# A change to a kernel

A Trainium2 kernel in Tile. Each change is traced through the code before it is run; then its result is given, and at the end why.

## The inputs

From the reference program:

~~~python
D_MODEL = 2048
BATCH = 1
SEQ = 256
DEPTH = 2
CHUNK = 64
EXPAND = 2
D_INNER = EXPAND * D_MODEL
HEAD_DIM = 128
N_HEADS = D_INNER // HEAD_DIM
N_LEFT_CHUNKS = 8
BAND = (N_LEFT_CHUNKS + 1) * CHUNK
REL_CLIP = 256
N_REL = 2 * REL_CLIP + 1
Q_BLOCK = 128
N_A_LAYERS = DEPTH // 2
N_B_LAYERS = DEPTH - N_A_LAYERS
EPS = 1e-6
NEG_INF = -1e30
kernel_name = "yoco_chunked_relbias_forgetting_attn"
_drawn_inputs = setup_inputs
def setup_inputs(seed: int = 0) -> dict:
    key = jax.random.key(seed)
    ks = jax.random.split(key, 16)
    f32 = jnp.float32
    d_scale = D_MODEL ** -0.5
    out_scale = 0.5 * D_INNER ** -0.5
    x = jax.random.normal(ks[0], (BATCH, SEQ, D_MODEL), f32)
    a_norm = 1.0 + 0.02 * jax.random.normal(ks[1], (N_A_LAYERS, D_MODEL), f32)
    a_w_in = d_scale * jax.random.normal(ks[2], (N_A_LAYERS, D_MODEL, 4 * D_INNER), f32)
    a_rel_bias = 0.1 * jax.random.normal(ks[3], (N_A_LAYERS, N_HEADS, N_REL), f32)
    a_w_out = out_scale * jax.random.normal(ks[4], (N_A_LAYERS, D_INNER, D_MODEL), f32)
    kv_norm = 1.0 + 0.02 * jax.random.normal(ks[5], (D_MODEL,), f32)
    kv_w = d_scale * jax.random.normal(ks[6], (D_MODEL, 2 * D_INNER), f32)
    f_w = d_scale * jax.random.normal(ks[7], (D_MODEL, N_HEADS), f32)
    f_b = jnp.linspace(1.0, 5.0, N_HEADS, dtype=f32) + 0.1 * jax.random.normal(ks[8], (N_HEADS,), f32)
    b_norm = 1.0 + 0.02 * jax.random.normal(ks[9], (N_B_LAYERS, D_MODEL), f32)
    b_w_in = d_scale * jax.random.normal(ks[10], (N_B_LAYERS, D_MODEL, 2 * D_INNER), f32)
    b_w_out = out_scale * jax.random.normal(ks[11], (N_B_LAYERS, D_INNER, D_MODEL), f32)
    final_norm = 1.0 + 0.02 * jax.random.normal(ks[12], (D_MODEL,), f32)
    return {"x": x, "a_norm": a_norm, "a_w_in": a_w_in, "a_rel_bias": a_rel_bias,
            "a_w_out": a_w_out, "kv_norm": kv_norm, "kv_w": kv_w, "f_w": f_w,
            "f_b": f_b, "b_norm": b_norm, "b_w_in": b_w_in, "b_w_out": b_w_out,
            "final_norm": final_norm}
def setup_inputs(seed=0):
    import zlib
    import numpy as np
    out = dict(_drawn_inputs(seed))
    spreads = {}
    factors = {'a_norm': 8.0,
     'a_rel_bias': 8.0,
     'kv_norm': 8.0,
     'f_w': 2.932,
     'b_norm': 8.0,
     'final_norm': 2.903}
    for name, (base, spread) in spreads.items():
        noise = np.random.default_rng([zlib.crc32(name.encode()), seed]).standard_normal(out[name].shape)
        drawn = base * np.exp(spread * noise) if base else spread * noise
        out[name] = __import__('jax').numpy.asarray(drawn.astype(out[name].dtype))
    for name, factor in factors.items():
        out[name] = (out[name] * factor).astype(out[name].dtype)
    return out
~~~

## The kernel

This version passes the check below.

~~~python
import numpy as np
from contextlib import ExitStack
import concourse.bass as bass
import concourse.tile as tile
from concourse import mybir
from concourse.masks import make_identity
from concourse._compat import with_exitstack
F32 = mybir.dt.float32
F32R = mybir.dt.float32r
AF = mybir.ActivationFunctionType
OP = mybir.AluOpType
AX = mybir.AxisListType
P = 128
S = 256
NT = S // P
D = 2048
DI = 4096
H = 32
DH = 128
CHUNK = 64
REL = 256
NREL = 2 * REL + 1
EPS = 1e-6
NEG = -1e30
SCALE = DH ** -0.5
KD = D // P
KI = DI // P
HG = 2
NG = H // HG
GC = HG * DH
UN = 512
KB = 2
SQ = 32
RAW = 3
LB = 4
DEPTH = 2
LATE = 8
KEPT = 5
BIG = 8
TERMS = 8
QK_STEPS = {0: 1, 1: 1, 2: 1, 3: 1, 4: 1, 5: 1, 6: 1, 7: 1}
PV_STEPS = {0: 2, 1: 1, 2: 1, 3: 1, 4: 1, 5: 1, 6: 1}
B1_STEPS = {0: 2, 1: 1, 2: 1, 3: 1, 4: 1, 5: 1, 6: 1, 7: 1}
B2_STEPS = {0: 2, 1: 1, 3: 1, 4: 1, 5: 1, 6: 1}
BO_STEPS = {i: 2 if i < 4 else 1 for i in range(16)}
def r32(ap):
    return ap.bitcast(F32)
@with_exitstack
def trunk(ctx, tc, x, a_norm, a_w_in, a_rel, a_w_out, kv_norm, kv_w, f_w, f_b,
          b_norm, b_w_in, b_w_out, final_norm, out):
    nc = tc.nc
    pe, act, dve, pool, sp = nc.tensor, nc.scalar, nc.vector, nc.gpsimd, nc.sync
    const = ctx.enter_context(tc.tile_pool(name="const", bufs=1))
    big = ctx.enter_context(tc.tile_pool(name="big", bufs=16))
    stream = ctx.enter_context(tc.tile_pool(name="stream", bufs=3))
    att = ctx.enter_context(tc.tile_pool(name="att", bufs=1))
    small = ctx.enter_context(tc.tile_pool(name="small", bufs=2))
    ps_acc = ctx.enter_context(tc.tile_pool(name="ps_acc", bufs=4, space=bass.MemoryType.PSUM))
    ps_at = ctx.enter_context(tc.tile_pool(name="ps_at", bufs=4, space=bass.MemoryType.PSUM))
    dram = ctx.enter_context(tc.tile_pool(name="dram", bufs=1, space=bass.MemoryType.DRAM))
    def bank(name):
        return ps_at.tile([P, 512], F32, name=name, tag="at")
    def big_tile(shape, dt, name):
        return big.tile(shape, dt, name=name, tag="big")
    xf = x.rearrange("b (t p) d -> p (b t) d", p=P)
    of = out.rearrange("b (t p) d -> p (b t) d", p=P)
    ident = const.tile([P, P], F32, name="ident")
    make_identity(nc, ident)
    gain = const.tile([P, 3 * KD], F32, name="gain")
    warm = const.tile([P, 1], F32, name="warm")
    pool.memset(warm, 0.0)
    act.activation(warm, warm, AF.Exp)
    def load_gains(norms, k0, eng):
        n = len(norms) * KD
        grow = small.tile([2 * KD, P], F32, name=f"grow{k0}", tag="grow", bufs=1)
        for i, g in enumerate(norms):
            eng.dma_start(out=grow[i * KD:(i + 1) * KD, :], in_=g.rearrange("(k p) -> k p", p=P))
        ps = bank(f"gain_ps{k0}")
        pe.transpose(ps[:, :n], grow[:n], ident[:n, :n])
        return dve.tensor_copy(gain[:, k0:k0 + n], ps[:, :n])
    gain_a = load_gains([a_norm], 0, act)
    GA, GKV, GB = 0, KD, 2 * KD
    def rstd_of(ssq, name):
        v = small.tile([P, NT], F32, name=f"v_{name}", tag="rs_v")
        dve.tensor_scalar(v, ssq, 1.0 / D, EPS, op0=OP.mult, op1=OP.add)
        sd = small.tile([P, NT], F32, name=f"sd_{name}", tag="rs_sd")
        act.activation(sd, v, AF.Sqrt)
        y = small.tile([P, NT], F32, name=f"y_{name}", tag="rs_y")
        dve.reciprocal(y, sd)
        r = const.tile([P, NT], F32, name=f"rstd_{name}")
        e = small.tile([P, NT], F32, name=f"e_{name}", tag="rs_e")
        dve.tensor_mul(e, y, y)
        dve.tensor_mul(e, e, v)
        dve.tensor_scalar(e, e, -0.5, 1.5, op0=OP.mult, op1=OP.add)
        dve.tensor_mul(r, y, e)
        hr = const.tile([P, NT], F32, name=f"half_{name}")
        dve.tensor_scalar(hr, r, 0.5, None, op0=OP.mult)
        return r, hr
    class Stat:
        def __init__(self, name, n):
            self.hi = [big_tile([P, BIG, S], F32R, name=f"{name}h{i}") for i in range(n // BIG)]
            self.lo = [big_tile([P, BIG, S], F32R, name=f"{name}l{i}") for i in range(n // BIG)]
        def h(self, k):
            return self.hi[k // BIG][:, k % BIG, :]
        def l(self, k):
            return self.lo[k // BIG][:, k % BIG, :]
    def advance(side, n=1):
        if side is not None:
            for _ in range(n):
                next(side, None)
    def finish(side):
        advance(side, 99)
    made = []
    def split_x(dst, src_ps, k, g0):
        hi, lo = dst.h(k), dst.l(k)
        gk = gain[:, g0 + k:g0 + k + 1]
        made.append(act.activation(hi, src_ps, AF.Copy, scale=gk))
        dve.scalar_tensor_tensor(lo, src_ps, gk, r32(hi), op0=OP.mult, op1=OP.subtract)
    def x_to_T(src, k0, outs):
        banks = []
        for c in range(0, 4, 2):
            ps = bank(f"xT_{k0 + c}")
            for i in range(2):
                for t in range(NT):
                    pe.transpose(ps[:, i * S + t * P:i * S + (t + 1) * P],
                                 src[t][:, (c + i) * P:(c + i + 1) * P], ident)
            banks.append(ps)
        for c in range(4):
            for dst, g0 in outs:
                split_x(dst, banks[c // 2][:, c % 2 * S:(c % 2 + 1) * S], k0 + c, g0)
            yield
    done = []
    def mm3(acc, lhs, k, t, hi, lo, nk):
        ts = slice(t * P, (t + 1) * P)
        pe.matmul(acc[t], lhs.h(k)[:, ts], hi, start=k == 0, stop=False)
        pe.matmul(acc[t], lhs.h(k)[:, ts], lo, start=False, stop=False)
        done.append(pe.matmul(acc[t], lhs.l(k)[:, ts], hi, start=False, stop=k == nk - 1))
    class Feed:
        def __init__(self, specs):
            self.todo = ((spec, b) for spec in specs for b in range(spec["nk"] // KB))
            self.ready = []
            self.his, self.splits = [], []
        def load(self, spec, b):
            first = spec["name"] == "aqk0" and b < LB // KB
            n = KB if first else LB
            if b % (LB // KB) == 0:
                self.raw = stream.tile([P, LB, UN], F32, name=f"{spec['name']}_raw{b}", tag="raw", bufs=RAW)
            r0 = b * KB % LB
            if first or r0 == 0:
                width = UN // len(spec["segs"])
                wr = spec["w"].rearrange("(k p) c -> p k c", p=P)
                for i, c in enumerate(spec["segs"]):
                    sp.dma_start(out=self.raw[:, r0:r0 + n, i * width:(i + 1) * width],
                                 in_=wr[:, b * KB:b * KB + n, c:c + width])
            return self.raw[:, r0:r0 + KB]
        def begin(self):
            spec, b = next(self.todo, (None, 0))
            return spec and (spec, b, self.load(spec, b))
        def prepare(self, begun=None):
            begun = begun or self.begin()
            if not begun:
                return
            spec, b, raw = begun
            nm, h = spec["name"], b - (spec["nk"] // KB - spec["late"])
            if 0 <= h < spec["kept"]:
                both = big_tile([P, 2, KB, UN], F32R, f"{nm}_keep{b}")
                hi, lo = both[:, 0], both[:, 1]
            else:
                hi = stream.tile([P, KB, UN], F32R, name=f"{nm}_hi{b}", tag="hi")
                lo = stream.tile([P, KB, UN], F32R, name=f"{nm}_lo{b}", tag="lo")
            self.his.append(act.activation(hi, raw, AF.Copy))
            self.splits.append(dve.tensor_sub(lo, raw, r32(hi)))
            self.ready.append((hi, lo))
        def fill(self):
            while len(self.ready) <= DEPTH:
                n = len(self.ready)
                self.prepare()
                if len(self.ready) == n:
                    break
        def get(self):
            self.fill()
            return self.ready.pop(0)
    def spec(name, w, segs, nk, late=0, kept=0):
        return dict(name=name, w=w, segs=segs, nk=nk, late=late, kept=kept)
    specs = []
    for g in range(NG):
        specs.append(spec(f"aqk{g}", a_w_in, [g * GC, DI + g * GC], KD))
        specs.append(spec(f"avg{g}", a_w_in, [2 * DI + g * GC, 3 * DI + g * GC], KD))
    for u in range(4):
        specs.append(spec(f"ao{u}", a_w_out, [u * UN], KI))
    for g in range(NG):
        specs.append(spec(f"bkv{g}", kv_w, [g * GC, DI + g * GC], KD))
        specs.append(spec(f"bqg{g}", b_w_in, [g * GC, DI + g * GC], KD))
    for u in range(4):
        last = u == 3
        specs.append(spec(f"bo{u}", b_w_out, [u * UN], KI, LATE if last else 0, KEPT if last else 0))
    feed = Feed(specs)
    order = iter(specs)
    def unit(lhs):
        sp_ = next(order)
        nk, nb = sp_["nk"], sp_["nk"] // KB
        acc = [ps_acc.tile([P, UN], F32, name=f"{sp_['name']}_acc{t}", tag="acc") for t in range(NT)]
        held = []
        for b in range(nb):
            hi, lo = feed.get()
            hold = b >= nb - sp_["late"]
            if hold:
                held.append((b, hi, lo))
            for j in range(KB):
                for t in range(1 if hold else NT):
                    mm3(acc, lhs, b * KB + j, t, hi[:, j], lo[:, j], nk)
            yield acc
        for b, hi, lo in held:
            for j in range(KB):
                mm3(acc, lhs, b * KB + j, 1, hi[:, j], lo[:, j], nk)
    def flip(dst, src, i):
        for j in range(P // SQ):
            dve.transpose(dst[j * SQ:(j + 1) * SQ, ..., i * SQ:(i + 1) * SQ],
                          src[i * SQ:(i + 1) * SQ, ..., j * SQ:(j + 1) * SQ])
    def evac_scaled(acc, c0, c1, rs, dst):
        for t in range(NT):
            act.activation(dst[:, t], acc[t][:, c0:c1], AF.Copy, scale=rs[:, t:t + 1])
    def split(src, tag):
        hi = att.tile(list(src.shape), F32R, name=f"{tag}h", tag=f"{tag}h")
        act.activation(hi, src, AF.Copy)
        lo = att.tile(list(src.shape), F32R, name=f"{tag}l", tag=f"{tag}l")
        dve.tensor_sub(lo, src, r32(hi))
        return hi, lo
    def dot3(out_, a, b, stop=True):
        pe.matmul(out_, a[0], b[0], start=True, stop=False)
        pe.matmul(out_, a[0], b[1], start=False, stop=False)
        pe.matmul(out_, a[1], b[0], start=False, stop=stop)
    def attention(g, bias1, bias0, qkT, vg, half, ocat):
        kh, kl = split(qkT[:, HG:], "wide")
        qh, ql = split(qkT[:, :HG, P:], "q1")
        yield
        s1p = bank("s1p")[:, :].rearrange("p (i s) -> p i s", i=HG)
        s0p = bank("s0p")[:, :HG * P].rearrange("p (i s) -> p i s", i=HG)
        for i in range(HG):
            dot3(s1p[:, i], (qh[:, i], ql[:, i]), (kh[:, i], kl[:, i]))
        for i in range(HG):
            pe.matmul(s0p[:, i], qkT[:, i, :P], qkT[:, HG + i, :P], start=True, stop=True)
        s = att.tile([P, HG, 1 + NT, P], F32, name="s", tag="s")
        sv = s.rearrange("p i c k -> p i (c k)")
        nm = small.tile([P, NT, HG], F32, name="nm")
        sm = small.tile([P, NT, HG], F32, name="sm")
        for t, sp_, s_, bias in ((1, s1p, sv[:, :, P:], bias1), (0, s0p, sv[:, :, :P], bias0)):
            dve.scalar_tensor_tensor(s_, sp_, SCALE, bias, op0=OP.mult, op1=OP.add)
            dve.tensor_reduce(nm[:, t], s_, axis=AX.X, op=OP.max, negate=True)
            for i in range(HG):
                act.activation(s_[:, i], s_[:, i], AF.Exp, bias=nm[:, t, i:i + 1],
                               accum_out=sm[:, t, i:i + 1])
            yield
        pT = att.tile([P, HG, 1 + NT, P], F32, name="pT")
        for b in range(P // SQ):
            flip(pT, s, b)
            yield
        ph, pl = split(pT[:, :, :NT].rearrange("p i c q -> p i (c q)"), "wide")
        c = small.tile([P, NT, HG], F32, name="csc")
        dve.reciprocal(c, sm)
        dve.tensor_mul(c, c, half[:, :, None].to_broadcast([P, NT, HG]))
        (vh, vl, v1), gs = vg()
        for t in range(NT):
            for i in range(HG):
                cols = slice(i * DH, (i + 1) * DH)
                act.activation(gs[:, t, cols], gs[:, t, cols], AF.Copy, scale=c[:, t, i:i + 1])
        yield
        gT = att.tile([P, HG, NT, P], F32, name="gT", tag="s")
        gsv, gTv = gs.rearrange("p t (i d) -> p t i d", d=DH), gT.rearrange("p i t q -> p t i q")
        for b in range(P // SQ):
            flip(gTv, gsv, b)
            if b % 2:
                yield
        op = bank("op").rearrange("p (i s) -> p i s", i=HG)
        for i in range(HG):
            cols = slice(i * DH, (i + 1) * DH)
            dot3(op[:, i], (vh[:, cols], vl[:, cols]), (ph[:, i], pl[:, i]), False)
            pe.matmul(op[:, i, P:], v1[:, cols], pT[:, i, NT], start=False, stop=True)
        yield
        oT = att.tile([P, HG, S], F32, name="oT", tag="pT")
        dve.tensor_mul(oT, op, gT.rearrange("p i t q -> p i (t q)"))
        h0 = g * HG
        hi = ocat.hi[h0 // BIG][:, h0 % BIG:h0 % BIG + HG, :]
        lo = ocat.lo[h0 // BIG][:, h0 % BIG:h0 % BIG + HG, :]
        act.activation(hi, oT, AF.Copy)
        dve.tensor_sub(lo, oT, r32(hi))
        yield
    def v_split(acc, c0, rs):
        hi = att.tile([P, GC], F32R, name="vh")
        lo = att.tile([P, GC], F32R, name="vl")
        v1 = att.tile([P, GC], F32, name="v1")
        src = acc[0][:, c0:c0 + GC]
        act.activation(hi, src, AF.Copy, scale=rs[:, 0:1])
        dve.scalar_tensor_tensor(lo, src, rs[:, 0:1], r32(hi), op0=OP.mult, op1=OP.subtract)
        act.activation(v1, acc[1][:, c0:c0 + GC], AF.Copy, scale=rs[:, 1:2])
        return hi, lo, v1
    def flip_rows(qkT, rows_, c0, c1):
        dst = qkT[:, c0:c1].rearrange("p c (t q) -> p t c q", t=NT)
        src = rows_.rearrange("p t (c d) -> p t c d", d=DH)[:, :, c0:c1]
        for b in range(P // SQ):
            flip(dst, src, b)
            yield
    def rows(n, name):
        return att.tile([P, NT, n], F32, name=name, tag=name)
    def heads(name):
        return att.tile([P, 2 * HG, S], F32, name=name, tag="qkT")
    def gate_from(acc, c0, half):
        gs = att.tile([P, NT, GC], F32, name="gs")
        for t in range(NT):
            th = gs[:, t]
            act.activation(th, acc[t][:, c0:c0 + GC], AF.Tanh, scale=half[:, t:t + 1])
            dve.scalar_tensor_tensor(gs[:, t], th, 1.0, acc[t][:, c0:c0 + GC], op0=OP.add, op1=OP.mult)
        return gs
    xT = Stat("xT", KD)
    xs = [big_tile([P, D], F32, name=f"x{t}") for t in range(NT)]
    ssq = const.tile([P, NT, 4], F32, name="ssq")
    def load_x(q):
        cs = slice(q * UN, (q + 1) * UN)
        for t in range(NT):
            sp.dma_start(out=xs[t][:, cs], in_=xf[:, t, cs])
    def flip_x(q):
        cs = slice(q * UN, (q + 1) * UN)
        return x_to_T([xs[t][:, cs] for t in range(NT)], q * 4, [(xT, GA)])
    def norm_a():
        junk = att.tile([P, UN], F32, name="junk", tag="s")
        for q in range(4):
            cs = slice(q * UN, (q + 1) * UN)
            for t in range(NT):
                dve.scalar_tensor_tensor(junk, xs[t][:, cs], 1.0, xs[t][:, cs],
                                         op0=OP.mult, op1=OP.mult, accum_out=ssq[:, t, q:q + 1])
        tot = const.tile([P, NT], F32, name="tot")
        dve.tensor_reduce(tot, ssq, axis=AX.X, op=OP.add)
        return rstd_of(tot, "a")
    def first():
        for q in range(1, 4):
            load_x(q)
            with tc.issue_after(done[-1].ins):
                finish(flip_x(q))
            yield
            yield
    with tc.issue_after(gain_a.ins):
        load_x(0)
        raw0 = feed.begin()
        splits = flip_x(0)
        next(splits)
        with tc.issue_after(made[-1].ins):
            feed.prepare(raw0)
        with tc.issue_after(feed.his[0].ins):
            finish(splits)
            with tc.issue_after(made[-1].ins):
                feed.fill()
    ahead = first()
    oA = Stat("oA", KI)
    def side_a(g, accs):
        tb = att.tile([P, HG, S], F32, name="tb", tag="tb")
        for lo_, hi_, c0 in ((0, CHUNK, CHUNK), (CHUNK, P, 0)):
            sp.dma_start(out=tb[lo_:hi_, :, c0:], in_=bass.AP(
                tensor=a_rel.tensor, offset=a_rel.offset + g * HG * NREL + REL + 1 - P + lo_ + c0,
                ap=[[1, hi_ - lo_], [NREL, HG], [1, S - c0]]))
        pool.memset(tb[:CHUNK, :, :CHUNK], NEG)
        bias1 = tb[:, :, ::-1]
        bias0 = tb[:, :, P - 1::-1]
        qk = rows(UN, "qk")
        evac_scaled(accs["qk"], 0, UN, rsA, qk)
        yield
        qkT = heads("qkT")
        yield from flip_rows(qkT, qk, 0, 2 * HG)
        def vg():
            return accs["v"], accs["g"]
        yield from attention(g, bias1, bias0, qkT, vg, halfA, oA)
    def close_vg(accs):
        accs["v"] = v_split(accs["vg"], 0, rsA)
        accs["g"] = gate_from(accs["vg"], GC, halfA)
    def drive(gen, side, steps):
        acc = None
        for i, acc in enumerate(gen):
            advance(side, steps.get(i, 0))
        return acc
    prev = None
    for g in range(NG):
        accs = {}
        accs["qk"] = drive(unit(xT),
                           prev if g else ahead, PV_STEPS if g else {i: 1 for i in range(8)})
        if g == 0:
            load_gains([kv_norm, b_norm], KD, sp)
            with tc.issue_after(feed.splits[4].ins):
                rsA, halfA = norm_a()
        finish(prev)
        prev = side_a(g, accs)
        advance(prev)
        accs["vg"] = drive(unit(xT), prev, QK_STEPS)
        close_vg(accs)
    x1d = dram.tile([P, NT, D], F32, name="x1d")
    ssq1 = const.tile([P, NT, 4], F32, name="ssq1")
    xkv = Stat("xkv", KD)
    xb = Stat("xb", KD)
    def x1_to_T(xin, u):
        xinT = heads("xinT")
        for _ in flip_rows(xinT, xin, 0, 2 * HG):
            yield
        for i in range(4):
            for dst, g0 in ((xkv, GKV), (xb, GB)):
                split_x(dst, xinT[:, i], u * 4 + i, g0)
            yield
    for u in range(4):
        cs = slice(u * UN, (u + 1) * UN)
        xin = rows(UN, "qk")
        for t in range(NT):
            sp.dma_start(out=xin[:, t], in_=xf[:, t, cs])
        acc = drive(unit(oA), prev, BO_STEPS if u else PV_STEPS)
        finish(prev)
        prev = None
        for t in range(NT):
            dve.tensor_add(xin[:, t], acc[t], xin[:, t])
            sp.dma_start(out=x1d[:, t, cs], in_=xin[:, t])
        if u < 3:
            prev = x1_to_T(xin, u)
        else:
            finish(x_to_T([xin[:, t] for t in range(NT)], u * 4, [(xkv, GKV), (xb, GB)]))
        for t in range(NT):
            act.activation(att.tile([P, UN], F32, name="junk", tag="s"), xin[:, t], AF.Square, accum_out=ssq1[:, t, u:u + 1])
    tot1 = const.tile([P, NT], F32, name="tot1")
    dve.tensor_reduce(tot1, ssq1, axis=AX.X, op=OP.add)
    rsB, halfB = rstd_of(tot1, "b")
    fw = att.tile([P, KD, H], F32, name="fw", tag="s")
    sp.dma_start(out=fw, in_=f_w.rearrange("(k p) h -> p k h", p=P))
    fwh = att.tile([P, KD, H], F32R, name="fwh", tag="wideh")
    fwl = att.tile([P, KD, H], F32R, name="fwl", tag="widel")
    act.activation(fwh, fw, AF.Copy)
    dve.tensor_sub(fwl, fw, r32(fwh))
    fb = const.tile([P, H], F32, name="fb")
    sp.dma_start(out=fb, in_=bass.AP(tensor=f_b.tensor, offset=f_b.offset, ap=[[0, P], [1, H]]))
    cum = const.tile([P, NT, H], F32, name="cum")
    cumd = dram.tile([H, S], F32, name="cumd")
    def forget():
        zp = bank("zp")[:H, :S]
        for k in range(KD):
            pe.matmul(zp, fwh[:, k], xkv.h(k), start=k == 0, stop=False)
            pe.matmul(zp, fwl[:, k], xkv.h(k), start=False, stop=False)
            pe.matmul(zp, fwh[:, k], xkv.l(k), start=False, stop=k == KD - 1)
        zT = const.tile([H, S], F32, name="cTs")
        act.activation(zT, zp, AF.Copy)
        yield
        ps = bank("fps")
        for t in range(NT):
            pe.transpose(ps[:, t * H:(t + 1) * H], zT[:, t * P:(t + 1) * P], ident[:H, :H])
        n = NT * H
        wt = att.tile([P, 6, n], F32, name="f_work", tag="s")
        w = {nm: wt[:, i] for i, nm in enumerate(("z", "a", "e", "s", "s2", "q"))}
        w["l"] = const.tile([P, n], F32, name="f_l")
        for t in range(NT):
            dve.scalar_tensor_tensor(w["z"][:, t * H:(t + 1) * H], ps[:, t * H:(t + 1) * H],
                                     rsB[:, t:t + 1], fb, op0=OP.mult, op1=OP.add)
        dve.scalar_tensor_tensor(w["a"], w["z"], -1.0, w["z"], op0=OP.mult, op1=OP.max)
        act.activation(w["e"], w["a"], AF.Exp, scale=-1.0)
        dve.tensor_scalar(w["s2"], w["e"], 2.0, None, op0=OP.add)
        dve.reciprocal(w["s"], w["s2"])
        dve.tensor_mul(w["s"], w["s"], w["e"])
        dve.tensor_mul(w["s2"], w["s"], w["s"])
        dve.tensor_scalar(w["q"], w["s2"], 1.0 / (2 * TERMS + 1), None, op0=OP.mult)
        for i in range(TERMS - 1, 0, -1):
            dve.scalar_tensor_tensor(w["q"], w["q"], 1.0 / (2 * i + 1), w["s2"], op0=OP.add, op1=OP.mult)
        dve.scalar_tensor_tensor(w["q"], w["q"], 1.0, w["s"], op0=OP.add, op1=OP.mult)
        dve.tensor_scalar(w["a"], w["z"], 0.0, None, op0=OP.min)
        dve.scalar_tensor_tensor(w["l"], w["q"], -2.0, w["a"], op0=OP.mult, op1=OP.add)
        yield
        triu = att.tile([P, P], F32, name="triu", tag="vh")
        pool.memset(triu, 1.0)
        pool.affine_select(out=triu, in_=triu, compare_op=OP.is_ge, fill=0.0, base=0,
                           pattern=[[1, P]], channel_multiplier=-1)
        ones = att.tile([P, P], F32, name="ones", tag="vl")
        pool.memset(ones, 1.0)
        cp = bank("cp")
        for t in range(NT):
            for c in range(t + 1):
                pe.matmul(cp[:, t * H:(t + 1) * H], triu if c == t else ones, w["l"][:, c * H:(c + 1) * H],
                          start=c == 0, stop=c == t)
        dve.tensor_copy(cum, cp[:, :n].rearrange("p (t h) -> p t h", t=NT))
        yield
        cT = bank("cT")
        for t in range(NT):
            pe.transpose(cT[:H, t * P:(t + 1) * P], cum[:, t], ident)
        dve.tensor_copy(zT, cT[:H, :S])
        sp.dma_start(out=cumd, in_=zT)
        yield
    oB = Stat("oB", KI)
    def side_b(g, accs):
        cb = att.tile([P, HG, S], F32, name="cb", tag="tb")
        sp.dma_start(out=cb, in_=bass.AP(tensor=cumd.tensor, offset=cumd.offset + g * HG * S,
                                           ap=[[0, P], [S, HG], [1, S]]))
        d0 = att.tile([P, HG, P], F32, name="d0")
        for i in range(HG):
            h = g * HG + i
            act.activation(d0[:, i], cb[:, i, :P], AF.Identity, bias=cum[:, 0, h:h + 1], scale=-1.0)
            act.activation(cb[:, i], cb[:, i], AF.Identity, bias=cum[:, 1, h:h + 1], scale=-1.0)
        for ap in (cb[:, :, P:], d0):
            pool.affine_select(out=ap, in_=ap, compare_op=OP.is_ge, fill=NEG, base=0,
                               pattern=[[0, HG], [-1, P]], channel_multiplier=1)
        qk = rows(UN, "qk")
        evac_scaled(accs["kv"], 0, GC, rsB, qk[:, :, GC:])
        v = v_split(accs["kv"], GC, rsB)
        yield
        qkT = heads("qkT")
        yield from flip_rows(qkT, qk, HG, 2 * HG)
        evac_scaled(accs["qg"], 0, GC, rsB, qk[:, :, :GC])
        gs = gate_from(accs["qg"], GC, halfB)
        yield
        yield from flip_rows(qkT, qk, 0, HG)
        yield from attention(g, cb, d0, qkT, lambda: (v, gs), halfB, oB)
    prev = None
    fg = forget()
    for g in range(NG):
        accs = {}
        accs["kv"] = drive(unit(xkv), prev, B1_STEPS)
        accs["qg"] = drive(unit(xb),
                           prev if g else fg, B2_STEPS if g else {1: 1, 2: 1, 4: 1, 6: 1})
        finish(prev)
        prev = side_b(g, accs)
        advance(prev, 6)
    gfin = big_tile([P, D], F32, name="gfin")
    sp.dma_start(out=gfin, in_=bass.AP(tensor=final_norm.tensor, offset=final_norm.offset, ap=[[0, P], [1, D]]))
    ssq2 = const.tile([P, NT, 4], F32, name="ssq2")
    xg = [big_tile([P, D], F32, name=f"xg{t}") for t in range(NT)]
    def residual(acc, xin, u, t):
        cs = slice(u * UN, (u + 1) * UN)
        dve.tensor_add(xin[:, t], acc[t], xin[:, t])
        act.activation(att.tile([P, UN], F32, name="junk", tag="s"), xin[:, t], AF.Square,
                       accum_out=ssq2[:, t, u:u + 1])
        dve.scalar_tensor_tensor(xg[t][:, cs], xin[:, t], -0.5, gfin[:, cs], op0=OP.mult, op1=OP.mult)
    part = const.tile([P, NT], F32, name="part")
    def norm_head():
        dve.tensor_reduce(part, ssq2[:, :, :3], axis=AX.X, op=OP.add)
        dve.tensor_scalar(part, part, 1.0 / D, EPS, op0=OP.mult, op1=OP.add)
    def finish_tile(t):
        w = small.tile([P, 5], F32, name=f"fin{t}", tag="fin")
        v, sd, y, e, r = (w[:, i:i + 1] for i in range(5))
        dve.tensor_scalar(v, ssq2[:, t, 3:4], 1.0 / D, part[:, t:t + 1], op0=OP.mult, op1=OP.add)
        act.activation(sd, v, AF.Sqrt)
        dve.reciprocal(y, sd)
        dve.scalar_tensor_tensor(e, y, v, y, op0=OP.mult, op1=OP.mult)
        dve.scalar_tensor_tensor(r, e, -3.0, y, op0=OP.add, op1=OP.mult)
        for u in range(4):
            cs = slice(u * UN, (u + 1) * UN)
            if u % 2:
                act.activation(xg[t][:, cs], xg[t][:, cs], AF.Copy, scale=r)
            else:
                dve.tensor_scalar(xg[t][:, cs], xg[t][:, cs], r, None, op0=OP.mult)
            sp.dma_start(out=of[:, t, cs], in_=xg[t][:, cs])
    for u in range(4):
        xin = rows(UN, "qk")
        sp.dma_start(out=xin, in_=x1d[:, :, u * UN:(u + 1) * UN])
        last = u == 3
        acc = drive(unit(oB), prev, BO_STEPS)
        finish(prev)
        prev = None
        for t in range(NT):
            residual(acc, xin, u, t)
            if u == 2 and t == 1:
                norm_head()
            if last:
                finish_tile(t)
_INS = ["x", "a_norm", "a_w_in", "a_rel_bias", "a_w_out", "kv_norm", "kv_w", "f_w", "f_b",
        "b_norm", "b_w_in", "b_w_out", "final_norm"]
_LAYER = {"a_norm", "a_w_in", "a_rel_bias", "a_w_out", "b_norm", "b_w_in", "b_w_out"}
def kernel(**inputs):
    import concourse.bacc as bacc
    from concourse.bass_utils import run_bass_kernel_spmd
    nc = bacc.Bacc("TRN2", target_bir_lowering=False, num_devices=1)
    arrays, args = {}, []
    for name in _INS:
        a = np.ascontiguousarray(inputs[name])
        if name in _LAYER:
            a = a.reshape(a.shape[1:])
        arrays[f"in_{name}"] = a
        args.append(nc.dram_tensor(f"in_{name}", a.shape, mybir.dt.from_np(a.dtype), kind="ExternalInput").ap())
    o = nc.dram_tensor("out_0", (1, S, D), F32, kind="ExternalOutput").ap()
    with tile.TileContext(nc) as tc:
        trunk(tc, *args, o)
    r = run_bass_kernel_spmd(nc, [arrays], core_ids=[0])
    return r.results[0]["out_0"]
~~~

## The check

Each version is built for the chip and then run in the instruction-level simulator with its race detector on. The run must end, and the outputs must be finite and agree with the reference within bounds. A version can fail by a data race, a semaphore race, a deadlock, NaN or inf, wrong values, a read of memory that it has not written, or a refusal by the build. The simulator fills memory that was never written with NaN and refuses most reads of bytes that still belong to an earlier tile. Tile gives a tile its slot at its first write; tiles of one tag take their slots in the order in which the code first writes them, while other ready work may be reordered; a deadlock over slots is found when the kernel is built.

## Change 1, to the kernel above

~~~diff
--- before.py
+++ after.py
@@ -31,22 +31,23 @@
 UN = 512
 KB = 2
 SQ = 32
+NQ = P // SQ
 RAW = 3
-LB = 4
-DEPTH = 2
+SPLIT = 4
+DEPTH = 3
 LATE = 8
 KEPT = 5
 BIG = 8
 TERMS = 8
-QK_STEPS = {0: 1, 1: 1, 2: 1, 3: 1, 4: 1, 5: 1, 6: 1, 7: 1}
-PV_STEPS = {0: 2, 1: 1, 2: 1, 3: 1, 4: 1, 5: 1, 6: 1}
-B1_STEPS = {0: 2, 1: 1, 2: 1, 3: 1, 4: 1, 5: 1, 6: 1, 7: 1}
-B2_STEPS = {0: 2, 1: 1, 3: 1, 4: 1, 5: 1, 6: 1}
-BO_STEPS = {i: 2 if i < 4 else 1 for i in range(16)}
+QK_STEPS = {0: 1, 4: 1, 5: 1, 6: 1}
+PV_STEPS = {0: 1, 4: 1, 5: 1, 6: 1}
+B1_STEPS = {0: 1, 4: 1, 5: 1, 6: 1}
+B2_STEPS = {0: 1, 4: 1, 5: 1, 6: 1}
+BO_STEPS = {0: 1, 4: 1, 5: 1, 6: 1, 7: 1}
 def r32(ap):
     return ap.bitcast(F32)
 @with_exitstack
-def trunk(ctx, tc, x, a_norm, a_w_in, a_rel, a_w_out, kv_norm, kv_w, f_w, f_b,
+def trunk(ctx, tc, x, x_t, a_norm, a_w_in, a_rel, a_w_out, kv_norm, kv_w, f_w, f_b,
           b_norm, b_w_in, b_w_out, final_norm, out):
     nc = tc.nc
     pe, act, dve, pool, sp = nc.tensor, nc.scalar, nc.vector, nc.gpsimd, nc.sync
@@ -111,8 +112,8 @@
     def finish(side):
         advance(side, 99)
     made = []
-    def split_x(dst, src_ps, k, g0):
-        hi, lo = dst.h(k), dst.l(k)
+    def split_x(dst, src_ps, k, g0, like=lambda v: v):
+        hi, lo = like(dst.h(k)), like(dst.l(k))
         gk = gain[:, g0 + k:g0 + k + 1]
         made.append(act.activation(hi, src_ps, AF.Copy, scale=gk))
         dve.scalar_tensor_tensor(lo, src_ps, gk, r32(hi), op0=OP.mult, op1=OP.subtract)
@@ -141,18 +142,9 @@
             self.ready = []
             self.his, self.splits = [], []
         def load(self, spec, b):
-            first = spec["name"] == "aqk0" and b < LB // KB
-            n = KB if first else LB
-            if b % (LB // KB) == 0:
-                self.raw = stream.tile([P, LB, UN], F32, name=f"{spec['name']}_raw{b}", tag="raw", bufs=RAW)
-            r0 = b * KB % LB
-            if first or r0 == 0:
-                width = UN // len(spec["segs"])
-                wr = spec["w"].rearrange("(k p) c -> p k c", p=P)
-                for i, c in enumerate(spec["segs"]):
-                    sp.dma_start(out=self.raw[:, r0:r0 + n, i * width:(i + 1) * width],
-                                 in_=wr[:, b * KB:b * KB + n, c:c + width])
-            return self.raw[:, r0:r0 + KB]
+            raw = stream.tile([P, KB, UN], F32, name=f"{spec['name']}_raw{b}", tag="raw", bufs=RAW)
+            sp.dma_start(out=raw, in_=spec["w"][b])
+            return raw
         def begin(self):
             spec, b = next(self.todo, (None, 0))
             return spec and (spec, b, self.load(spec, b))
@@ -166,8 +158,8 @@
                 both = big_tile([P, 2, KB, UN], F32R, f"{nm}_keep{b}")
                 hi, lo = both[:, 0], both[:, 1]
             else:
-                hi = stream.tile([P, KB, UN], F32R, name=f"{nm}_hi{b}", tag="hi")
-                lo = stream.tile([P, KB, UN], F32R, name=f"{nm}_lo{b}", tag="lo")
+                hi = stream.tile([P, KB, UN], F32R, name=f"{nm}_hi{b}", tag="hi", bufs=SPLIT)
+                lo = stream.tile([P, KB, UN], F32R, name=f"{nm}_lo{b}", tag="lo", bufs=SPLIT)
             self.his.append(act.activation(hi, raw, AF.Copy))
             self.splits.append(dve.tensor_sub(lo, raw, r32(hi)))
             self.ready.append((hi, lo))
@@ -180,20 +172,20 @@
         def get(self):
             self.fill()
             return self.ready.pop(0)
-    def spec(name, w, segs, nk, late=0, kept=0):
-        return dict(name=name, w=w, segs=segs, nk=nk, late=late, kept=kept)
+    def spec(name, w, nk, late=0, kept=0):
+        return dict(name=name, w=w, nk=nk, late=late, kept=kept)
     specs = []
     for g in range(NG):
-        specs.append(spec(f"aqk{g}", a_w_in, [g * GC, DI + g * GC], KD))
-        specs.append(spec(f"avg{g}", a_w_in, [2 * DI + g * GC, 3 * DI + g * GC], KD))
+        specs.append(spec(f"aqk{g}", a_w_in[2 * g], KD))
+        specs.append(spec(f"avg{g}", a_w_in[2 * g + 1], KD))
     for u in range(4):
-        specs.append(spec(f"ao{u}", a_w_out, [u * UN], KI))
+        specs.append(spec(f"ao{u}", a_w_out[u], KI))
     for g in range(NG):
-        specs.append(spec(f"bkv{g}", kv_w, [g * GC, DI + g * GC], KD))
-        specs.append(spec(f"bqg{g}", b_w_in, [g * GC, DI + g * GC], KD))
+        specs.append(spec(f"bkv{g}", kv_w[g], KD))
+        specs.append(spec(f"bqg{g}", b_w_in[g], KD))
     for u in range(4):
         last = u == 3
-        specs.append(spec(f"bo{u}", b_w_out, [u * UN], KI, LATE if last else 0, KEPT if last else 0))
+        specs.append(spec(f"bo{u}", b_w_out[u], KI, LATE if last else 0, KEPT if last else 0))
     feed = Feed(specs)
     order = iter(specs)
     def unit(lhs):
@@ -213,35 +205,49 @@
         for b, hi, lo in held:
             for j in range(KB):
                 mm3(acc, lhs, b * KB + j, 1, hi[:, j], lo[:, j], nk)
-    def flip(dst, src, i):
-        for j in range(P // SQ):
-            dve.transpose(dst[j * SQ:(j + 1) * SQ, ..., i * SQ:(i + 1) * SQ],
-                          src[i * SQ:(i + 1) * SQ, ..., j * SQ:(j + 1) * SQ])
+    def turn(src, n, name):
+        y = att.tile([P, NQ, n, SQ], F32, name=f"{name}Y", tag="Y")
+        dve.transpose(y, src.rearrange("p n (j u) -> p j n u", u=SQ))
+        z = att.tile([P, NQ, n, SQ], F32, name=f"{name}Z", tag="Z")
+        for i in range(NQ):
+            for j in range(NQ):
+                sp.dma_start(out=z[j * SQ:(j + 1) * SQ, i], in_=y[i * SQ:(i + 1) * SQ, j])
+        return z
     def evac_scaled(acc, c0, c1, rs, dst):
         for t in range(NT):
             act.activation(dst[:, t], acc[t][:, c0:c1], AF.Copy, scale=rs[:, t:t + 1])
-    def split(src, tag):
-        hi = att.tile(list(src.shape), F32R, name=f"{tag}h", tag=f"{tag}h")
-        act.activation(hi, src, AF.Copy)
-        lo = att.tile(list(src.shape), F32R, name=f"{tag}l", tag=f"{tag}l")
-        dve.tensor_sub(lo, src, r32(hi))
+    def split(srcs, tag):
+        n, nt = len(srcs), srcs[0].shape[1]
+        hi = att.tile([P, n, nt * P], F32R, name=f"{tag}h", tag=f"{tag}h")
+        lo = att.tile([P, n, nt * P], F32R, name=f"{tag}l", tag=f"{tag}l")
+        for k, src in enumerate(srcs):
+            h, l = (v[:, k].rearrange("p (t i u) -> p t i u", t=nt, u=SQ) for v in (hi, lo))
+            act.activation(h, src, AF.Copy)
+            dve.tensor_sub(l, src, r32(h))
         return hi, lo
     def dot3(out_, a, b, stop=True):
         pe.matmul(out_, a[0], b[0], start=True, stop=False)
         pe.matmul(out_, a[0], b[1], start=False, stop=False)
         pe.matmul(out_, a[1], b[0], start=False, stop=stop)
-    def attention(g, bias1, bias0, qkT, vg, half, ocat):
-        kh, kl = split(qkT[:, HG:], "wide")
-        qh, ql = split(qkT[:, :HG, P:], "q1")
+    def attention(g, bias1, bias0, qk, vg, half, ocat):
+        z = turn(qk.rearrange("p t (c d) -> p (t c) d", d=DH), NT * 2 * HG, "qk")
+        qkT = z.rearrange("p i (t c) u -> p c t i u", t=NT)
+        yield
+        kh, kl = split([qkT[:, HG + i] for i in range(HG)], "wide")
+        qh, ql = split([qkT[:, i, 1:] for i in range(HG)], "q1")
+        q0 = att.tile([P, HG, P], F32, name="q0", tag="oT")
+        act.activation(q0.rearrange("p h (i u) -> p h i u", u=SQ),
+                       qkT[:, :HG, 0], AF.Copy)
         yield
         s1p = bank("s1p")[:, :].rearrange("p (i s) -> p i s", i=HG)
         s0p = bank("s0p")[:, :HG * P].rearrange("p (i s) -> p i s", i=HG)
         for i in range(HG):
             dot3(s1p[:, i], (qh[:, i], ql[:, i]), (kh[:, i], kl[:, i]))
         for i in range(HG):
-            pe.matmul(s0p[:, i], qkT[:, i, :P], qkT[:, HG + i, :P], start=True, stop=True)
-        s = att.tile([P, HG, 1 + NT, P], F32, name="s", tag="s")
-        sv = s.rearrange("p i c k -> p i (c k)")
+            pe.matmul(s0p[:, i], q0[:, i], qkT[:, HG + i, 0], start=True, stop=True)
+        NB = 1 + NT
+        sg = att.tile([P, HG * NB + NT * HG, P], F32, name="sg", tag="R")
+        sv = sg[:, :HG * NB].rearrange("p (i c) k -> p i (c k)", i=HG)
         nm = small.tile([P, NT, HG], F32, name="nm")
         sm = small.tile([P, NT, HG], F32, name="sm")
         for t, sp_, s_, bias in ((1, s1p, sv[:, :, P:], bias1), (0, s0p, sv[:, :, :P], bias0)):
@@ -250,35 +256,32 @@
             for i in range(HG):
                 act.activation(s_[:, i], s_[:, i], AF.Exp, bias=nm[:, t, i:i + 1],
                                accum_out=sm[:, t, i:i + 1])
-            yield
-        pT = att.tile([P, HG, 1 + NT, P], F32, name="pT")
-        for b in range(P // SQ):
-            flip(pT, s, b)
-            yield
-        ph, pl = split(pT[:, :, :NT].rearrange("p i c q -> p i (c q)"), "wide")
+            if t:
+                yield
+        yield
         c = small.tile([P, NT, HG], F32, name="csc")
         dve.reciprocal(c, sm)
         dve.tensor_mul(c, c, half[:, :, None].to_broadcast([P, NT, HG]))
         (vh, vl, v1), gs = vg()
         for t in range(NT):
             for i in range(HG):
-                cols = slice(i * DH, (i + 1) * DH)
-                act.activation(gs[:, t, cols], gs[:, t, cols], AF.Copy, scale=c[:, t, i:i + 1])
-        yield
-        gT = att.tile([P, HG, NT, P], F32, name="gT", tag="s")
-        gsv, gTv = gs.rearrange("p t (i d) -> p t i d", d=DH), gT.rearrange("p i t q -> p t i q")
-        for b in range(P // SQ):
-            flip(gTv, gsv, b)
-            if b % 2:
-                yield
+                act.activation(sg[:, HG * NB + t * HG + i], gs[:, t, i * DH:(i + 1) * DH], AF.Copy,
+                               scale=c[:, t, i:i + 1])
+        z = turn(sg, HG * NB + NT * HG, "sg")
+        pT = z[:, :, :HG * NB].rearrange("p i (h c) u -> p h c i u", h=HG)
+        gT = z[:, :, HG * NB:].rearrange("p i (t h) u -> p h t i u", t=NT)
+        yield
+        ph, pl = split([pT[:, i, :NT] for i in range(HG)], "wide")
+        yield
         op = bank("op").rearrange("p (i s) -> p i s", i=HG)
         for i in range(HG):
             cols = slice(i * DH, (i + 1) * DH)
             dot3(op[:, i], (vh[:, cols], vl[:, cols]), (ph[:, i], pl[:, i]), False)
             pe.matmul(op[:, i, P:], v1[:, cols], pT[:, i, NT], start=False, stop=True)
         yield
-        oT = att.tile([P, HG, S], F32, name="oT", tag="pT")
-        dve.tensor_mul(oT, op, gT.rearrange("p i t q -> p i (t q)"))
+        oT = att.tile([P, HG, S], F32, name="oT", tag="oT")
+        for i in range(HG):
+            dve.tensor_mul(*(v[:, i].rearrange("p (t i u) -> p t i u", t=NT, u=SQ) for v in (oT, op)), gT[:, i])
         h0 = g * HG
         hi = ocat.hi[h0 // BIG][:, h0 % BIG:h0 % BIG + HG, :]
         lo = ocat.lo[h0 // BIG][:, h0 % BIG:h0 % BIG + HG, :]
@@ -294,16 +297,8 @@
         dve.scalar_tensor_tensor(lo, src, rs[:, 0:1], r32(hi), op0=OP.mult, op1=OP.subtract)
         act.activation(v1, acc[1][:, c0:c0 + GC], AF.Copy, scale=rs[:, 1:2])
         return hi, lo, v1
-    def flip_rows(qkT, rows_, c0, c1):
-        dst = qkT[:, c0:c1].rearrange("p c (t q) -> p t c q", t=NT)
-        src = rows_.rearrange("p t (c d) -> p t c d", d=DH)[:, :, c0:c1]
-        for b in range(P // SQ):
-            flip(dst, src, b)
-            yield
     def rows(n, name):
-        return att.tile([P, NT, n], F32, name=name, tag=name)
-    def heads(name):
-        return att.tile([P, 2 * HG, S], F32, name=name, tag="qkT")
+        return att.tile([P, NT, n], F32, name=name, tag="R")
     def gate_from(acc, c0, half):
         gs = att.tile([P, NT, GC], F32, name="gs")
         for t in range(NT):
@@ -312,17 +307,16 @@
             dve.scalar_tensor_tensor(gs[:, t], th, 1.0, acc[t][:, c0:c0 + GC], op0=OP.add, op1=OP.mult)
         return gs
     xT = Stat("xT", KD)
+    xr = [big_tile([P, BIG, S], F32, name=f"xr{i}") for i in range(KD // BIG)]
     xs = [big_tile([P, D], F32, name=f"x{t}") for t in range(NT)]
     ssq = const.tile([P, NT, 4], F32, name="ssq")
-    def load_x(q):
-        cs = slice(q * UN, (q + 1) * UN)
-        for t in range(NT):
-            sp.dma_start(out=xs[t][:, cs], in_=xf[:, t, cs])
-    def flip_x(q):
-        cs = slice(q * UN, (q + 1) * UN)
-        return x_to_T([xs[t][:, cs] for t in range(NT)], q * 4, [(xT, GA)])
+    def load_xT(k0, k1):
+        sp.dma_start(out=xr[k0 // BIG][:, k0 % BIG:k0 % BIG + k1 - k0], in_=x_t[:, k0:k1])
+    def split_xT(k0, k1):
+        for k in range(k0, k1):
+            split_x(xT, xr[k // BIG][:, k % BIG], k, GA)
     def norm_a():
-        junk = att.tile([P, UN], F32, name="junk", tag="s")
+        junk = att.tile([P, UN], F32, name="junk", tag="tb")
         for q in range(4):
             cs = slice(q * UN, (q + 1) * UN)
             for t in range(NT):
@@ -332,23 +326,28 @@
         dve.tensor_reduce(tot, ssq, axis=AX.X, op=OP.add)
         return rstd_of(tot, "a")
     def first():
-        for q in range(1, 4):
-            load_x(q)
-            with tc.issue_after(done[-1].ins):
-                finish(flip_x(q))
+        for k in range(4, KD, 2):
+            split_xT(k, k + 2)
             yield
-            yield
+        for t in range(NT):
+            sp.dma_start(out=xs[t], in_=xf[:, t])
+        yield
     with tc.issue_after(gain_a.ins):
-        load_x(0)
+        load_xT(0, 2)
         raw0 = feed.begin()
-        splits = flip_x(0)
-        next(splits)
+        load_xT(2, 4)
+        split_xT(0, 1)
         with tc.issue_after(made[-1].ins):
             feed.prepare(raw0)
-        with tc.issue_after(feed.his[0].ins):
-            finish(splits)
-            with tc.issue_after(made[-1].ins):
-                feed.fill()
+        split_xT(1, 2)
+        raw1 = feed.begin()
+        load_xT(4, 8)
+        split_xT(2, 4)
+        feed.prepare(raw1)
+        feed.prepare()
+        load_xT(8, 12)
+        feed.prepare()
+        load_xT(12, 16)
     ahead = first()
     oA = Stat("oA", KI)
     def side_a(g, accs):
@@ -363,11 +362,9 @@
         qk = rows(UN, "qk")
         evac_scaled(accs["qk"], 0, UN, rsA, qk)
         yield
-        qkT = heads("qkT")
-        yield from flip_rows(qkT, qk, 0, 2 * HG)
         def vg():
             return accs["v"], accs["g"]
-        yield from attention(g, bias1, bias0, qkT, vg, halfA, oA)
+        yield from attention(g, bias1, bias0, qk, vg, halfA, oA)
     def close_vg(accs):
         accs["v"] = v_split(accs["vg"], 0, rsA)
         accs["g"] = gate_from(accs["vg"], GC, halfA)
@@ -380,10 +377,10 @@
     for g in range(NG):
         accs = {}
         accs["qk"] = drive(unit(xT),
-                           prev if g else ahead, PV_STEPS if g else {i: 1 for i in range(8)})
+                           prev if g else ahead, PV_STEPS if g else {i: 1 for i in range(7)})
         if g == 0:
             load_gains([kv_norm, b_norm], KD, sp)
-            with tc.issue_after(feed.splits[4].ins):
+            with tc.issue_after(feed.splits[6].ins):
                 rsA, halfA = norm_a()
         finish(prev)
         prev = side_a(g, accs)
@@ -395,16 +392,20 @@
     xkv = Stat("xkv", KD)
     xb = Stat("xb", KD)
     def x1_to_T(xin, u):
-        xinT = heads("xinT")
-        for _ in flip_rows(xinT, xin, 0, 2 * HG):
-            yield
+        z = turn(xin.rearrange("p t (c d) -> p (t c) d", d=P), NT * 4, "xin")
+        xinT = z.rearrange("p i (t c) u -> p c t i u", t=NT)
+        yield
         for i in range(4):
             for dst, g0 in ((xkv, GKV), (xb, GB)):
-                split_x(dst, xinT[:, i], u * 4 + i, g0)
+                for t in range(NT):
+                    split_x(dst, xinT[:, i, t], u * 4 + i, g0,
+                            lambda v: v[:, t * P:(t + 1) * P].rearrange("p (i u) -> p i u", u=SQ))
             yield
+    def xin_tile():
+        return att.tile([P, NT, UN], F32, name="xin", tag="R")
     for u in range(4):
         cs = slice(u * UN, (u + 1) * UN)
-        xin = rows(UN, "qk")
+        xin = xin_tile()
         for t in range(NT):
             sp.dma_start(out=xin[:, t], in_=xf[:, t, cs])
         acc = drive(unit(oA), prev, BO_STEPS if u else PV_STEPS)
@@ -418,11 +419,11 @@
         else:
             finish(x_to_T([xin[:, t] for t in range(NT)], u * 4, [(xkv, GKV), (xb, GB)]))
         for t in range(NT):
-            act.activation(att.tile([P, UN], F32, name="junk", tag="s"), xin[:, t], AF.Square, accum_out=ssq1[:, t, u:u + 1])
+            act.activation(att.tile([P, UN], F32, name="junk", tag="tb"), xin[:, t], AF.Square, accum_out=ssq1[:, t, u:u + 1])
     tot1 = const.tile([P, NT], F32, name="tot1")
     dve.tensor_reduce(tot1, ssq1, axis=AX.X, op=OP.add)
     rsB, halfB = rstd_of(tot1, "b")
-    fw = att.tile([P, KD, H], F32, name="fw", tag="s")
+    fw = att.tile([P, KD, H], F32, name="fw", tag="tb")
     sp.dma_start(out=fw, in_=f_w.rearrange("(k p) h -> p k h", p=P))
     fwh = att.tile([P, KD, H], F32R, name="fwh", tag="wideh")
     fwl = att.tile([P, KD, H], F32R, name="fwl", tag="widel")
@@ -445,7 +446,7 @@
         for t in range(NT):
             pe.transpose(ps[:, t * H:(t + 1) * H], zT[:, t * P:(t + 1) * P], ident[:H, :H])
         n = NT * H
-        wt = att.tile([P, 6, n], F32, name="f_work", tag="s")
+        wt = att.tile([P, 6, n], F32, name="f_work", tag="tb")
         w = {nm: wt[:, i] for i, nm in enumerate(("z", "a", "e", "s", "s2", "q"))}
         w["l"] = const.tile([P, n], F32, name="f_l")
         for t in range(NT):
@@ -499,14 +500,10 @@
         qk = rows(UN, "qk")
         evac_scaled(accs["kv"], 0, GC, rsB, qk[:, :, GC:])
         v = v_split(accs["kv"], GC, rsB)
-        yield
-        qkT = heads("qkT")
-        yield from flip_rows(qkT, qk, HG, 2 * HG)
         evac_scaled(accs["qg"], 0, GC, rsB, qk[:, :, :GC])
         gs = gate_from(accs["qg"], GC, halfB)
         yield
-        yield from flip_rows(qkT, qk, 0, HG)
-        yield from attention(g, cb, d0, qkT, lambda: (v, gs), halfB, oB)
+        yield from attention(g, cb, d0, qk, lambda: (v, gs), halfB, oB)
     prev = None
     fg = forget()
     for g in range(NG):
@@ -516,7 +513,7 @@
                            prev if g else fg, B2_STEPS if g else {1: 1, 2: 1, 4: 1, 6: 1})
         finish(prev)
         prev = side_b(g, accs)
-        advance(prev, 6)
+        advance(prev, 1)
     gfin = big_tile([P, D], F32, name="gfin")
     sp.dma_start(out=gfin, in_=bass.AP(tensor=final_norm.tensor, offset=final_norm.offset, ap=[[0, P], [1, D]]))
     ssq2 = const.tile([P, NT, 4], F32, name="ssq2")
@@ -524,7 +521,7 @@
     def residual(acc, xin, u, t):
         cs = slice(u * UN, (u + 1) * UN)
         dve.tensor_add(xin[:, t], acc[t], xin[:, t])
-        act.activation(att.tile([P, UN], F32, name="junk", tag="s"), xin[:, t], AF.Square,
+        act.activation(att.tile([P, UN], F32, name="junk", tag="tb"), xin[:, t], AF.Square,
                        accum_out=ssq2[:, t, u:u + 1])
         dve.scalar_tensor_tensor(xg[t][:, cs], xin[:, t], -0.5, gfin[:, cs], op0=OP.mult, op1=OP.mult)
     part = const.tile([P, NT], F32, name="part")
@@ -547,7 +544,7 @@
                 dve.tensor_scalar(xg[t][:, cs], xg[t][:, cs], r, None, op0=OP.mult)
             sp.dma_start(out=of[:, t, cs], in_=xg[t][:, cs])
     for u in range(4):
-        xin = rows(UN, "qk")
+        xin = xin_tile()
         sp.dma_start(out=xin, in_=x1d[:, :, u * UN:(u + 1) * UN])
         last = u == 3
         acc = drive(unit(oB), prev, BO_STEPS)
@@ -559,18 +556,33 @@
                 norm_head()
             if last:
                 finish_tile(t)
-_INS = ["x", "a_norm", "a_w_in", "a_rel_bias", "a_w_out", "kv_norm", "kv_w", "f_w", "f_b",
+_INS = ["x", "x_t", "a_norm", "a_w_in", "a_rel_bias", "a_w_out", "kv_norm", "kv_w", "f_w", "f_b",
         "b_norm", "b_w_in", "b_w_out", "final_norm"]
-_LAYER = {"a_norm", "a_w_in", "a_rel_bias", "a_w_out", "b_norm", "b_w_in", "b_w_out"}
+def _units(w, starts):
+    k = w.shape[0] // P
+    out = []
+    for parts in starts:
+        n = UN // len(parts)
+        cols = np.concatenate([w[:, c:c + n] for c in parts], axis=1)
+        out.append(cols.reshape(k // KB, KB, P, UN).transpose(0, 2, 1, 3))
+    return np.ascontiguousarray(np.stack(out))
 def kernel(**inputs):
     import concourse.bacc as bacc
     from concourse.bass_utils import run_bass_kernel_spmd
+    given = {n: np.asarray(a) for n, a in inputs.items()}
+    for name in ("a_norm", "a_w_in", "a_rel_bias", "a_w_out", "b_norm", "b_w_in", "b_w_out"):
+        given[name] = given[name].reshape(given[name].shape[1:])
+    given["x_t"] = given["x"].reshape(S, KD, P).transpose(2, 1, 0)
+    pairs = [[i * DI + g * GC, (i + 1) * DI + g * GC] for g in range(NG) for i in (0, 2)]
+    given["a_w_in"] = _units(given["a_w_in"], pairs)
+    for name in ("kv_w", "b_w_in"):
+        given[name] = _units(given[name], pairs[::2])
+    for name in ("a_w_out", "b_w_out"):
+        given[name] = _units(given[name], [[u * UN] for u in range(4)])
     nc = bacc.Bacc("TRN2", target_bir_lowering=False, num_devices=1)
     arrays, args = {}, []
     for name in _INS:
-        a = np.ascontiguousarray(inputs[name])
-        if name in _LAYER:
-            a = a.reshape(a.shape[1:])
+        a = np.ascontiguousarray(given[name])
         arrays[f"in_{name}"] = a
         args.append(nc.dram_tensor(f"in_{name}", a.shape, mybir.dt.from_np(a.dtype), kind="ExternalInput").ap())
     o = nc.dram_tensor("out_0", (1, S, D), F32, kind="ExternalOutput").ap()
~~~

### Trace

1. The diff in order.
 - Constants: `NQ` = 4, `SPLIT` = 4, `DEPTH` 2→3, and sparser step tables. `trunk` gains `x_t`.
 - `split_x` gains `like`, a view of its destinations.
 - `Feed.load`: one DMA per two-row block of host-packed weights. Raw tiles shrink to `[P, KB, UN]`; tags `hi` and `lo` get four slots.
 - `spec` drops `segs`; the weights are indexed by unit.
 - `flip` becomes `turn`: one DVE transpose into tag `Y`, then 16 DMAs into tag `Z`.
 - `split` takes a list. `attention` takes `qk`, adds `q0` (tag `oT`) and merges scores and gates into `sg` (tag `R`).
 - `rows` moves from tag `qk` to `R`; `heads` and `flip_rows` go.
 - x arrives transposed through `xr`; `first` and the prologue are rewritten.
 - `x1_to_T` uses `turn`; `xin_tile` uses tag `R`; `junk`, `fw` and `f_work` move to `tb`.
 - `side_b` loses yields and is advanced 1 instead of 6. The host packs the weights.

2. Weight layout. `_units` yields `[unit, b, p, KB, col]`, so `spec["w"][b]` is `[128, 2, 512]`, the shape of `raw`. `pairs` runs g outer and i in (0, 2) inner, so entry 2g holds q and k, and 2g+1 holds v and gate. `pairs[::2]` gives columns `g*GC` and `DI+g*GC`, the old segments. The layout agrees.

3. Feed slots. Four blocks are prepared by the prologue, and `fill` stops at four. The fifth `hi` waits for the matmuls of the first, which the code issues before the next `get`. The fourth raw waits for the first raw's `act` and `dve` reads, already coded. For `bo3` eight blocks are held: five in `big`, three in the four `hi` slots. That fits.

4. `turn` values. The 32×32 blockwise transpose gives `y[32i+a, j, n, u] = src[32i+u, n, 32j+a]`. The DMAs put block (i, j) at partitions 32j, index i, so `z[32j+a, i, n, u] = src[32i+u, n, 32j+a]`, a full transpose with the column in (i, u). The views `p i (t c) u -> p c t i u` match how `qk` is flattened, and `sg` splits at `HG*NB` = 6 blocks, then 4 gate blocks in (t, h) order. The Trainium skill page on the Vector engine says its transpose works on 32×32 blocks only, and the 16 DMAs supply the rest.

5. Space. `stream`: raw 24 KiB to 12 KiB, `hi` plus `lo` 24 KiB to 32 KiB, net −4 KiB. `att`: `s`, `pT`, `qk`, `qkT` (3072+3072+4096+4096 = 14336 bytes) give way to `R`, `Y`, `Z` at 5120 each and `oT` at 2048 (17408), net +3072. The total falls by 1 KiB. `big`: xT 4, xr 2, xs 2, oA 8 is 16 of 16 slots; later xkv 4 and xb 4 take the eight that xT, xr and xs leave.

6. First-unit reads. Chunks 0–3 are split in the prologue. `first` splits chunks 4–5 after b=0 and so on to 14–15 after b=5, while b reads chunks 2b and 2b+1; each precedes its read. The seventh step loads `xs`, before `norm_a`. All written first.

7. Tag `R` has one slot (`att` has `bufs=1`) and three kinds of tile: `qk`, `sg`, `xin`. The question is whether any first-write order makes a tile wait on itself. In layer A `side_a` writes `qk`, yield 1. `attention` turns it (yield 2), splits (yield 3), writes scores into `sg` (yield 4), second row tile (yield 5), then gates and `turn(sg)` (yield 6). `sg` follows `qk`, whose only reader is the first turn. Next g: `finish(prev)` precedes the new `qk`. This is orderly.

8. Layer A to the output projection. `advance(prev)` takes 1 step, and `QK_STEPS` {0, 4, 5, 6} takes 4 in the eight-block `avg15`, so five yields have run and `sg` is first written. Only then does u=0 write `xin` by DMA. Order: `qk`, `sg`, `xin`. `xin` needs `sg` released, and its remaining accessors (the gate copies and the transpose inside `turn`) need nothing from `xin`. They come later in the code but can be scheduled earlier. This closes.

9. Layer B loop. `side_b` now has one yield after both evacuations, then `attention`. After the qg unit, `finish(prev)` drains the old generator, `side_b(g)` starts, and `advance(prev, 1)` runs to that first yield: `qk` is written in `R` and nothing of `attention` has been traced. For g=0..14 the following units and `finish` trace `turn(qk)`, `sg`, and `turn(sg)` before the next `qk`. Order holds.

10. Layer B end, g=15. After `advance(prev, 1)` the slot holds `qk`; `sg` is not yet created. The final loop at u=0 then does `xin = xin_tile()` and `sp.dma_start(out=xin, in_=x1d[...])` before `drive(unit(oB), prev, BO_STEPS)`. So in tag `R` the first writes run `qk` (g=15), `xin` (u=0), `sg` (g=15), the last created when the driven `prev` reaches its softmax.

11. Following those waits. `xin` may enter once `turn(qk)` has read `qk`; that needs only `Y`. Then `sg` needs the release of `xin`. Its accessors include `residual`: `dve.tensor_add(xin[:, t], acc[t], xin[:, t])`, which needs `acc` from the full `unit(oB)`. That unit runs 16 blocks over 32 heads, and heads 30 and 31 are in `oB.hi[3]` and `oB.lo[3]`, written by `act.activation(hi, oT, AF.Copy)` and `dve.tensor_sub(lo, oT, r32(hi))` at the end of this same `attention(15)`. Those writes need `oT`, from `op` and `gT`, from `turn(sg)`. So `sg` waits for `xin`, `xin` for the accumulator, the accumulator for heads 30 and 31, and these for `sg`.

12. Could anything break the cycle? One slot for the tag, first writes taken in code order, so `sg` cannot pass `xin`. Reordering other ready work does not help, since every edge is data or slot. The old code had `xin` waiting on `qk` in the same place, but scores were in tag `s`, so no later tile of that tag was needed by `attention`. Merging `sg` and `xin` into `R`, with one step ahead rather than enough to create `sg`, closes the loop.

13. Remaining places. `oT` after `q0`: `q0` is read by the `s0p` matmuls, before. `tb`: `junk` is written, and `fw` and `f_work` are read, before `cb` of g=0; the u=0 `junk` of the last loop follows the final `cb` reads. The `s0p` right operand is a 4×32 strided fp32 view, 128 columns within one bank.

14. Forecast. The layouts, space and first writes hold, while the cycle in steps 10–11 is present on every schedule and involves slots only, so it should be met when the kernel is built, before any value is produced. A deadlock is expected.

Verdict before the run: it deadlocks (chance of passing: 4 in 100).

### Result

The version deadlocked.

~~~text
DeadlockException: Deadlock detected!
Tile sg_15071 (needed by I-15074, InstTensorScalarPtr from kernel.py::254) is waiting for a slot of tag 'R' of pool 'att' (bufs=1); all of that tag's slots are held by xin_14916.
Tile junk_15309 (needed by I-15310, InstActivation from kernel.py::524) is waiting for a slot of tag 'tb' of pool 'att' (bufs=1); all of that tag's slots are held by cb_14881.
Tile bo3_acc0_15920 (needed by I-15928, InstMatmult from kernel.py::136) is waiting for a slot of tag 'acc' of pool 'ps_acc' (bufs=4); all of that tag's slots are held by bo1_acc0_15318, bo1_acc1_15319, bo2_acc0_15618, bo2_acc1_15619.
Tile bo3_hi2_15892 (needed by I-15894, InstActivation from kernel.py::163) is waiting for a slot of tag 'hi' of pool 'stream' (bufs=4); all of that tag's slots are held by bo1_hi15_15538, bo2_hi15_15838, bo3_hi0_15856, bo3_hi1_15874.
Tile bo3_raw5_15958 (needed by I-15959, InstDMACopy from kernel.py::146) is waiting for a slot of tag 'raw' of pool 'stream' (bufs=3); all of that tag's slots are held by bo3_raw2_15890, bo3_raw3_15922, bo3_raw4_15940.
If the tiles on a line above must be live at the same time, raise bufs= for their tag or give some of them another tag.
  line 589, in kernel: with tile.TileContext(nc) as tc:
~~~

## Trying a fix

Step 10 has the order of tag `R`: `sg` of g=15 waits for `xin_14916`. The loop closes through `tb`. `xin` is released only after its `junk` square; `junk_15309` waits for `cb_14881`, whose remaining readers are the scores that first write `sg`. The accumulators still held are those of `bo1` and `bo2`, so `bo0` had finished without heads 30 and 31. That exposes a second slip: `side_b` writes those heads in its ninth step, but `advance(prev, 1)` plus the five steps of `BO_STEPS` makes six, and block 15 of `bo0` reads them before `finish(prev)`. The line that set both off is `advance(prev, 1)` at the last g. A repair can trace `sg` before `xin` and nine steps before block 15. A separate tag for `xin` would not mend the second.

~~~diff
--- before.py
+++ after.py
@@ -514,5 +514,5 @@
         finish(prev)
         prev = side_b(g, accs)
-        advance(prev, 1)
+        advance(prev, 4 if g == NG - 1 else 1)
     gfin = big_tile([P, D], F32, name="gfin")
     sp.dma_start(out=gfin, in_=bass.AP(tensor=final_norm.tensor, offset=final_norm.offset, ap=[[0, P], [1, D]]))
~~~

Four steps at g=15 reach the first scores, so `R` goes `qk`, `sg`, `xin`, and neither `sg` nor `cb` needs `xin` to be released. The five steps of `BO_STEPS` then bring nine, with heads 30 and 31 written after block 7 and before block 15. No tile, slot or byte is added. The remaining risk is a value or view fault in `turn` or the strided matmul operands, which the deadlock kept from being run. Chance of passing: 88 in 100.

The patched version passed the check.

The pass confirms that the patch cures the deadlock; the patched version was not run on a chip. No run tested the early read of heads 30 and 31 alone, so that slip rests on the code. With the patch three steps of `side_b` are traced before `bo0` instead of beside it, and the first `xin` load of the last loop waits for the transpose in `turn(sg)`. The `xin` load could instead be moved after the step that traces `turn(sg)`, but that alone mends only the order in tag `R`: the early read would still need three more steps before block 15.

## Why change 1 failed

The rule is from the check's text: a tile gets its slot at its first write, and tiles of one tag are first written in code order. Before the change the scores were in tag `s`, apart from `qk`, so `xin` could be written before them.

The second slip has its own rule. A read takes its data from the writes that the code places before it; a write placed later has to wait for that read. Before the change the generator was advanced six steps and `BO_STEPS` gave twenty more, so heads 30 and 31 were written well before the last block of `bo0`.

On a chip. The build stops while the instructions are being ordered, so no program exists and nothing reaches a chip.

The trace in hindsight. The forecast of a deadlock was right, and step 10's order of first writes decided it, but one arm of the cycle was wrong.

Step 11 lets the accumulator wait for heads 30 and 31. Three of the generator's steps run only in `finish(prev)`, after block 15's matmuls are traced, so those matmuls do not wait for that write. Step 12's "every edge is data or slot" and step 14's "the cycle in steps 10–11 is present on every schedule" rest on that edge and are false with it; the cycle that exists runs through `tb`.

The trace missed that early read, so step 14's "first writes hold" is false as well. The patched version lacks it, because it takes four steps before the last loop.

Step 13 set `junk` against `cb` and dismissed it because it "follows the final `cb` reads". That holds in code order, but the wait it brings is the missing edge.

To carry over. When tiles are merged into one tag or a side generator's steps are moved or thinned, list the tag's first writes across the loop boundary and follow each holder's remaining readers through their own tags. Count also whether the steps reach each write of the generator before the unit reads it.
